# A change to a kernel

A Trainium2 kernel in Tile. Each change is traced through the code before it is run; then its result is given, and at the end why.

## The inputs

From the reference program:

~~~python
D_MODEL = 1024
BATCH = 1
SEQ = 256
DEPTH = 2
GRID_W = 64
CTX_LEN = 256
A_WIDTH = 512
A_GROUPS = 4
A_GROUP_DIM = A_WIDTH // A_GROUPS
A_CHUNK = 128
B_HEADS = 4
B_HEAD_DIM = 64
B_QK = B_HEADS * 2 * B_HEAD_DIM
B_V = B_HEADS * 2 * B_HEAD_DIM
Q_BLOCK = 128
ROPE_BASE = 10000.0
C_HEADS = 4
C_HEAD_DIM = 128
C_WIDTH = C_HEADS * C_HEAD_DIM
C_CONV = 3
GDN_CHUNK = 64
N_BRANCHES = 3
D_FF = 2816
FFN_CONV = 3
EPS = 1e-6
IN_SPLITS = (A_WIDTH, A_WIDTH, B_QK, B_QK, B_V, C_WIDTH, C_WIDTH, C_WIDTH, C_WIDTH,
             2 * C_HEADS, 2 * C_HEADS, N_BRANCHES * D_MODEL)
D_IN = sum(IN_SPLITS)
kernel_name = 'hybrid_gated_branch_diffusion_block'
~~~

The reference program's inputs, by name, type and shape:

~~~text
x: float32 [1, 256, 1024]
c: float32 [1, 1024]
ctx: float32 [1, 256, 1024]
c_ctx: float32 [1024]
w_mod: float32 [2, 1024, 6144]
b_mod: float32 [2, 6144]
norm1_g: float32 [2, 1024]
w_in: float32 [2, 1024, 7696]
sgu_norm_g: float32 [2, 4, 128]
sgu_w: float32 [2, 4, 128, 128]
sgu_b: float32 [2, 4, 128]
w_a_br: float32 [2, 512, 1024]
q_norm_g: float32 [2, 64]
k_norm_g: float32 [2, 64]
lambda_q1: float32 [2, 64]
lambda_k1: float32 [2, 64]
lambda_q2: float32 [2, 64]
lambda_k2: float32 [2, 64]
subln_g: float32 [2, 128]
w_b_br: float32 [2, 512, 1024]
conv_qkv_w: float32 [2, 3, 1536]
a_log: float32 [2, 2, 4]
dt_bias: float32 [2, 2, 4]
gdn_norm_g: float32 [2, 128]
w_c_br: float32 [2, 512, 1024]
w_o: float32 [2, 1024, 1024]
norm2_g: float32 [2, 1024]
w_up: float32 [2, 1024, 5632]
conv_ffn_w: float32 [2, 3, 5632]
w_down: float32 [2, 2816, 1024]
~~~

## The kernel

This version passes the check below. Parts that the changes do not touch are left out, as marked.

~~~python
import itertools
import math
from contextlib import ExitStack
import numpy as np
import concourse.bass as bass
import concourse.tile as tile
from concourse import mybir
F32 = mybir.dt.float32
F32R = mybir.dt.float32r
BF16 = mybir.dt.bfloat16
I32 = mybir.dt.int32
AF = mybir.ActivationFunctionType
ALU = mybir.AluOpType
AX = mybir.AxisListType
PSUM = bass.MemoryType.PSUM
L = 2
D = 1024
NT = 512
SEQ = 256
DFF = 2816
EPS = 1e-6
NEG = -30000.0
AHEAD = 300000
PO = {}
# ... lines 25 to 29 left out
NP = _o
NPP = PO["cq"][0]
CO = {}
# ... lines 33 to 37 left out
NCST = _o
NFIRST = CO["tri0"][0]
NKEEP = CO["mE"][0]
def shape_constants():
    c = np.zeros((128, NCST), np.float32)
    def put(name, a):
        s, e = CO[name]
        c[:, s:e] = np.asarray(a, np.float32).reshape(128, e - s)
# ... lines 46 to 49 left out
    same = half[:, None] == half[None, :]
# ... lines 51 to 69 left out
    put("eye4", np.tile(np.eye(32), (4, 1)))
    put("eye2", np.tile(np.eye(16), (8, 1)))
    nf = 16
# ... lines 73 to 83 left out
def host_layout(i):
# ... lines 85 to 95 left out
    def fm(a):
        l, k, m = a.shape
        return a.reshape(l, k // 128, 128, m // 128, 128).transpose(0, 3, 2, 1, 4)
# ... lines 99 to 109 left out
    o["sgub"] = f(np.broadcast_to(i["sgu_b"].reshape(L, 1, 512), (L, 128, 512)))
    pr = np.zeros((L, 128, NP), np.float32)
    def put(name, a):
        s, e = PO[name]
        pr[:, :, s:e] = a
    def cols(a):
        return a.reshape(L, -1, 128).transpose(0, 2, 1)
    def rep(a):
        return np.broadcast_to(a.reshape(L, 1, -1), (L, 128, a.reshape(L, -1).shape[1]))
# ... lines 119 to 134 left out
    o["lam"] = f(rep(np.stack([i["lambda_q1"], i["lambda_k1"], i["lambda_q2"], i["lambda_k2"]], 1)))
    o["par"] = f(pr.transpose(1, 0, 2))
    o["cst"] = shape_constants()
    return o
def steps(it, *counts):
    for n in counts:
        for _ in range(n):
            next(it, None)
        yield
def body(tc, a, out, dbg=None):
    nc = tc.nc
    es = ExitStack()
    with es:
        _Kernel(tc, a, out, es, dbg).run()
class _Kernel:
    def __init__(self, tc, a, out, es, dbg):
        self._gt = (None, None)
        self.tc, self.nc, self.a, self.out, self.dbg = tc, tc.nc, a, out, dbg or {}
        pool = lambda n, b, **k: es.enter_context(tc.tile_pool(name=n, bufs=b, **k))
        self.cp = pool("cp", 1)
        self.wp = pool("wp", 2)
        self.hp = pool("hp", 1)
        self.sp = pool("sp", 1)
        self.tp = pool("tp", 3)
        self.dp = pool("dp", 1, space=bass.MemoryType.DRAM)
        self.ps = pool("ps", 1, space=PSUM)
    def dump(self, name, ap):
        if name in self.dbg:
            self.nc.sync.dma_start(out=self.dbg[name], in_=ap)
    def slot(self, i, name, shape, dt=F32):
        return self.sp.tile(shape, dt, tag=f"S{i}", name=name)
    def tmp(self, name, shape, dt=F32, tag="t2", bufs=None):
        return self.tp.tile(shape, dt, tag=tag, name=name, **({} if bufs is None else {"bufs": bufs}))
    def small(self, name, shape, tag=None, bufs=1):
        return self.cp.tile(shape, F32, tag=tag or name, name=name, bufs=bufs)
    BANKS = {"p": 2, "g": 3, "a": 2, "b": 1}
    def bank(self, tag, name):
        return self.ps.tile([128, 512], F32, tag=tag, name=name, bufs=self.BANKS[tag])
    def C(self, name):
        s, e = CO[name]
        return self.cst0[:, s:e] if e <= NFIRST else self.cst[:, s - NFIRST:e - NFIRST]
    def P(self, l, name, j=None, n=1):
        s, e = PO[name]
        par = self.part[:, l, :] if e <= NPP else self.par[l]
        off = 0 if e <= NPP else NPP
        if j is None:
            return par[:, s - off:e - off]
        return par[:, s - off + j:s - off + j + n]
    def tt(self, out, a, b, op):
        self.nc.vector.tensor_tensor(out=out, in0=a, in1=b, op=op)
    def mul(self, out, a, b):
        self.tt(out, a, b, ALU.mult)
    def add(self, out, a, b):
        self.tt(out, a, b, ALU.add)
    def sub(self, out, a, b):
        self.tt(out, a, b, ALU.subtract)
    def ts(self, out, a, s1, s2, op0, op1):
        self.nc.vector.tensor_scalar(out=out, in0=a, scalar1=s1, scalar2=s2, op0=op0, op1=op1)
    def stt(self, out, a, s, b, op0, op1):
        self.nc.vector.scalar_tensor_tensor(out=out, in0=a, scalar=s, in1=b, op0=op0, op1=op1)
    def act(self, out, a, f, scale=1.0, bias=0.0, **k):
        self.nc.scalar.activation(out, a, f, bias=bias, scale=scale, **k)
    def mm(self, out, lhsT, rhs, start=True, stop=True, **k):
        self.nc.tensor.matmul(out, lhsT, rhs, start=start, stop=stop, **k)
    def rsqrt(self, out, src, scale, bias, chain):
        nc = self.nc
        shape = list(out.shape)
        v, t = (self.cp.tile(shape, F32, tag="rsq" + n + chain, name="rsq" + n, bufs=1) for n in "vt")
        if bias is None:
            v = src
        elif isinstance(bias, float):
            self.ts(v, src, scale, bias, ALU.mult, ALU.add)
        else:
            self.stt(v, src, scale, bias, ALU.mult, ALU.add)
        self.ts(out.bitcast(I32), v.bitcast(I32), -0.5, float(0x5F3759DF), ALU.mult, ALU.add)
        self.mul(t, out, out)
        self.mul(t, t, v)
        self.stt(t, t, -10 / 3, t, ALU.add, ALU.mult)
        self.stt(out, t, 5.0, out, ALU.add, ALU.mult)
        self.mul(t, out, out)
        self.stt(t, t, -0.5 * 0.375 ** 3, v, ALU.mult, ALU.mult)
        self.stt(out, t, 1.5 * 0.375, out, ALU.add, ALU.mult)
    def split(self, hi, lo, src):
        self.act(hi, src, AF.Copy)
        self.sub(lo, src, hi.bitcast(F32))
    def wload(self, src, n):
        r = self.wp.tile([128, n], F32, tag="wr", name="wr", bufs=3)
        self.nc.sync.dma_start(out=r, in_=src)
        return r
    def wblock(self, src, n, step):
        hi, lo = [], []
        r = self.wload(src, n)
        for s in range(0, n, step):
            m = min(step, n - s)
            h = self.wp.tile([128, m], F32R, tag="wh", name="wh", bufs=4)
            o = self.wp.tile([128, m], F32R, tag="wl", name="wl", bufs=4)
            self.split(h, o, r[:, s:s + m])
            hi.append(h)
            lo.append(o)
        return hi, lo
    def mm3(self, ps, wh, wl, xh, xl, first, last):
        self.mm(ps, wh, xh, start=first, stop=False)
        self.mm(ps, wl, xh, start=False, stop=False)
        self.mm(ps, wh, xl, start=False, stop=last)
    def proj_fm(self, src, kt, xh, xl, c0, ps):
        wh, wl = self.wblock(src, kt * 128, 512)
        for k in range(kt):
            i, s = k // 4, slice(k % 4 * 128, k % 4 * 128 + 128)
            self.mm3(ps[:, :NT - c0], wh[i][:, s], wl[i][:, s], xh[:, k, c0:], xl[:, k, c0:], k == 0, k == kt - 1)
    def first_load(self, srcs, i, j):
        r = self.wp.tile([128, 2, 512], F32, tag="wr", name="wr2", bufs=3)
        for n in range(2):
            self.nc.sync.dma_start(out=r[:, n], in_=srcs[j + n][:, 4 * i:4 * i + 4].rearrange("p k m -> p (k m)"))
        self.ahead[i, j] = r
    def first_w(self, srcs, i, js):
        w = []
        for j in js:
            if j % 2 == 0:
                if (i, j) not in self.ahead:
                    self.first_load(srcs, i, j)
                r = self.ahead.pop((i, j))
            h, o = (self.wp.tile([128, 512], F32R, tag=t, name=t, bufs=4) for t in ("wh", "wl"))
            self.split(h, o, r[:, j % 2])
            w.append((h, o))
        return w
    def proj_first(self, srcs, xh, xl, c0, pss):
        n = NT - c0
        for i in range(2):
            for j0 in range(0, len(srcs), 4):
                js = range(j0, min(j0 + 4, len(srcs)))
                if i == 0 and j0 == 0:
                    next(self.rest, None)
                w = self.first_w(srcs, i, js)
                parts = ([0, 1], [2, 3]) if i == 0 and j0 == 0 else ([0, 1, 2, 3],)
                for ks in parts:
                    if i + j0 + ks[0] > 0:
                        next(self.rest, None)
                    order = [(k, j) for k in ks for j in js]
                    if i == 1:
                        order.sort(key=lambda t: t[1])
                    for k, j in order:
                        s = slice(128 * k, 128 * k + 128)
                        kk = 4 * i + k
                        wh, wl = w[j - j0]
                        self.mm3(pss[j][:, :n], wh[:, s], wl[:, s], xh[:, kk, c0:], xl[:, kk, c0:], kk == 0, kk == 7)
    def run(self):
        nc = self.nc
        self.ahead, self.late, self.alt = {}, [], 0
        xf, N = self.start()
        xsrc = self.a["xT"]
        for l in range(L):
            last = l == L - 1
            if l > 0:
                self.load_par(l)
            hh, hl = self.norm_end(N, iter(()) if last else self.first)
            c0 = 256 if last else 0
            if not last:
# ... lines 292 to 294 left out
            N = self.ffn(l, hh, hl, xf, c0)
            if not last:
                xsrc = self.dp.tile([128, 8, NT], F32, tag="xs", name="xs")
# ... lines 298 to 301 left out
    def load_par(self, l, eng=None):
        self.par[l] = self.cp.tile([128, NP - NPP], F32, tag="par", name="par")
        (eng or self.nc.scalar).dma_start(out=self.par[l], in_=self.a["par"][:, l, NPP:])
    def start(self):
        nc = self.nc
        cT = self.cp.tile([128, 8, 2], F32, tag="cT", name="cT")
        nc.sync.dma_start(out=cT, in_=self.a["cT"])
        self.cst0 = self.cp.tile([128, NFIRST], F32, tag="cst0", name="cst0")
        nc.sync.dma_start(out=self.cst0, in_=self.a["cst"][:, :NFIRST])
        self.part = self.cp.tile([128, L, NPP], F32, tag="part", name="part")
        nc.sync.dma_start(out=self.part, in_=self.a["par"][:, :, :NPP])
        xf = self.load_x(self.a["xT"], nc.sync, 2)
        self.par = {}
        self.sc = self.cp.tile([128, 8, 32], F32, tag="scond", name="scond")
# ... lines 316 to 319 left out
        self.wm = {}
# ... lines 321 to 327 left out
        mods = self.mod_first(order)
        self.first = steps(mods, 0, 1)
        mods = steps(mods, 1, 2, 2, 2)
        N = self.norm_begin(0, 0, xf, 0, mods=mods)
# ... lines 332 to 334 left out
    def load_rest(self):
        nc = self.nc
        self.load_par(0, nc.sync)
        self.cst = self.cp.tile([128, NKEEP - NFIRST], F32, tag="cst", name="cst")
        nc.sync.dma_start(out=self.cst, in_=self.a["cst"][:, NFIRST:NKEEP])
        mk = self.tmp("mk", [128, 256])
        nc.sync.dma_start(out=mk, in_=self.a["cst"][:, NKEEP:])
        self.identb = self.cp.tile([128, 128], BF16, tag="identb", name="identb")
        nc.vector.tensor_copy(self.identb, self.C("ident"))
        self.maskb = self.cp.tile([128, 2, 128], BF16, tag="maskb", name="maskb")
        nc.vector.tensor_copy(self.maskb.rearrange("p a b -> p (a b)"), mk)
    def load_x(self, src, eng=None, step=4):
        t = [self.slot(4 + j, f"xf{j}", [128, 4, NT]) for j in range(2)]
        for j in range(2):
            for i in range(0, 4, step):
                (eng or self.nc.scalar).dma_start(out=t[j][:, i:i + step], in_=src[:, 4 * j + i:4 * j + i + step])
        return _Two(t)
    def lam(self, l):
# ... lines 353 to 355 left out
        v = lt.rearrange("p (a b d) -> p a b d", a=2, b=2)
        pr = self.tmp("lamp", [128, 2, 64])
        s = self.small("lams", [128, 2])
        self.mul(pr, v[:, :, 0], v[:, :, 1])
        nc.vector.tensor_reduce(out=s, in_=pr, axis=AX.X, op=ALU.add)
        self.act(s, s, AF.Exp)
        li = 0.8 - 0.6 * math.exp(-0.3 * l)
        t = self.nlam[l] = self.small("nlam", [128, 1])
        self.sub(t, s[:, 1:2], s[:, 0:1])
        nc.vector.tensor_scalar_add(t, t, -li)
    def mod_ahead(self, which, places):
        for (g, h), i in zip(which, places):
            self.wm[g, h] = r = self.slot(i, "wm", [128, 8, 256])
            self.nc.sync.dma_start(out=r, in_=self.a["wmod"][g, h])
    def mod_product(self, pm, r):
        for k in range(8):
            q = k % 4
            self.mm(pm[32 * q:32 * q + 32, :], self.sc[:, k, :], r[:, k], start=k < 4, stop=k >= 4)
    def mod_finish(self, l, pm, j, n):
        m4 = self.tmp("m4", [128, 128 * n])
        self.nc.vector.transpose(m4, pm)
        mv = m4.rearrange("p (j b r) -> p b j r", b=4, r=32)
        pc = self.bank("b", "pmc")
        for b in range(4):
            self.mm(pc[32 * b:32 * b + 32, 0:2 * n], self.C("eye4"), mv[:, b, :, 0:2], tile_position=(0, 32 * b))
        self.add(self.modv[l][:, j:j + n, :], pc[:, 0:2 * n].rearrange("p (j v) -> p j v", v=2),
                 self.P(l, "bmod", j, n).unsqueeze(2).to_broadcast([128, n, 2]))
    def mod(self):
        nc = self.nc
        sb = self.cp.tile([128, 2, 1024], F32, tag="scb", name="scb")
        nc.sync.dma_start(out=sb, in_=self.a["cB"])
        self.act(sb, sb, AF.Silu)
        for n in range(80):
            l, j = (0, 16 + n) if n < 32 else (1, n - 32)
            vs = (0, 1) if l == 0 or j < 16 else (1,)
            w = self.wp.tile([128, 1024], F32, tag="wm", name="wmt", bufs=1)
            nc.sync.dma_start(out=w, in_=self.a["wmt"][n])
            if n % 4 == 0:
                m4 = self.small("m4", [128, 4, 2], bufs=2)
            for v in vs:
                o = w if v else self.tmp("mj", [128, 1024], BF16)
                nc.vector.scalar_tensor_tensor(out=o, in0=w, scalar=1.0, in1=sb[:, v], op0=ALU.mult, op1=ALU.mult,
                                               accum_out=m4[:, n % 4, v:v + 1])
            if n % 4 == 3:
# ... lines 400 to 402 left out
    def more(self, n=1):
        for _ in range(n):
            next(self.mods, None)
    def mod_first(self, order):
        for g, h in order:
            pm = self.bank("g", "pmod")
            self.mod_product(pm[:, :256], self.wm.pop((g, h)))
            self.mod_finish(0, pm[:, :256], 4 * g + 2 * h, 2)
            yield
    def norm_begin(self, l, n, xf, c0, slots=(), mods=None):
        N = dict(l=l, n=n, xf=xf, c0=c0, mods=mods, s=24 * n)
        N["xn"] = _Two([self.slot(i, "xn", [128, 4, NT]) for i in slots]) if slots else xf
        N["a1"] = self.small(f"a1_{l}{n}", [128, 8, 2])
        N["hh"] = self.hp.tile([128, 8, NT], F32R, tag="hh", name="hh")
        N["hl"] = self.hp.tile([128, 8, NT], F32R, tag="hl", name="hl")
        N["sum"] = self.tmp("sqs", [128, NT - c0], tag="go", bufs=4)
        if mods is None:
            self.norm_gain(N, 0, 8, c0 // 256)
        return N
    def norm_gain(self, N, k0, k1, v=0):
        g = self.P(N["l"], "n2g" if N["n"] else "n1g", k0, k1 - k0).unsqueeze(2).to_broadcast([128, k1 - k0, 2 - v])
        self.stt(N["a1"][:, k0:k1, v:], self.modv[N["l"]][:, N["s"] + 8 + k0:N["s"] + 8 + k1, v:], 1.0, g, ALU.add,
                 ALU.mult)
    @staticmethod
    def halves(c0):
        return [(v, slice(256 * v, 256 * v + 256)) for v in range(c0 // 256, 2)]
    def norm_add(self, N, k):
        x, c0 = N["xf"], N["c0"]
        if k == 0:
            self.act(N["sum"], x[:, k, c0:], AF.Square)
        else:
            sq = self.tmp("sq", [128, NT - c0])
            self.act(sq, x[:, k, c0:], AF.Square)
            self.add(N["sum"], N["sum"], sq)
        if N["mods"] is None:
            for v, cs in self.halves(c0):
                self.nc.vector.tensor_scalar_mul(N["xn"][:, k, cs], x[:, k, cs], N["a1"][:, k, v:v + 1])
    def norm_end(self, N, fill=iter(())):
        c0, mods, hh, hl, xn, a1, s = (N[i] for i in ("c0", "mods", "hh", "hl", "xn", "a1", "s"))
        mv = self.modv[N["l"]]
        nt = (NT - c0) // 128
        halves = self.halves(c0)
        next(fill, None)
        pss = self.bank("b", "pss")
        for t in range(nt):
            self.mm(pss[:, t:t + 1], N["sum"][:, t * 128:t * 128 + 128], self.C("ones")[:, 0:1])
        rs = self.small("rs", [128, 4], bufs=2)
        self.rsqrt(rs[:, :nt], pss[:, :nt], 1.0 / D, EPS, "n")
        next(fill, None)
        pb = self.bank("a", "pb")
        for t in range(nt):
            self.mm(pb[:, 128 * t:128 * t + 128], rs[:, t:t + 1].to_broadcast([128, 128]), self.C("ident"))
        for k in range(8):
            if mods is None:
                self.mul(xn[:, k, c0:], xn[:, k, c0:], pb[:, :NT - c0])
                for v, cs in halves:
                    sh = mv[:, s + k, v:v + 1]
                    self.act(hh[:, k, cs], xn[:, k, cs], AF.Identity, bias=sh)
                    self.stt(hl[:, k, cs], xn[:, k, cs], sh, hh[:, k, cs].bitcast(F32), ALU.add, ALU.subtract)
        def rest():
            for k0 in range(0, 8, 2):
                if k0 < 4:
                    for k in (k0, k0 + 1):
                        self.mul(xn[:, k, c0:], xn[:, k, c0:], pb[:, :NT - c0])
                next(mods)
                self.norm_gain(N, k0, k0 + 2)
                for k in (k0, k0 + 1):
                    for v, cs in halves:
                        sc, sh = a1[:, k, v:v + 1], mv[:, s + k, v:v + 1]
                        if k0 < 4:
                            self.act(hh[:, k, cs], xn[:, k, cs], AF.Identity, scale=sc, bias=sh)
                            self.ts(xn[:, k, cs], xn[:, k, cs], sc, sh, ALU.mult, ALU.add)
                        else:
                            self.stt(xn[:, k, cs], xn[:, k, cs], sc, pb[:, cs], ALU.mult, ALU.mult)
                            self.act(hh[:, k, cs], xn[:, k, cs], AF.Identity, bias=sh)
                            self.stt(hl[:, k, cs], xn[:, k, cs], sh, hh[:, k, cs].bitcast(F32), ALU.add, ALU.subtract)
                    if k0 < 4:
                        self.sub(hl[:, k, c0:], xn[:, k, c0:], hh[:, k, c0:].bitcast(F32))
# ... lines 481 to 484 left out
    def mixer(self, l, hh, hl, xsrc, c0):
# ... lines 486 to 489 left out
        with self.tc.high_priority(offset=AHEAD):
            self.gdn_keys(g)
        with self.tc.high_priority(offset=AHEAD):
            U = self.gdn_solve(g)
        self.attn_project()
        with self.tc.high_priority(offset=AHEAD):
            self.gdn_intra(g)
        with self.tc.high_priority(offset=AHEAD):
# ... lines 498 to 506 left out
        with self.tc.high_priority(offset=AHEAD):
# ... lines 508 to 511 left out
        N = self.norm_begin(l, 1, xf, c0, (6, 7))
        for m in range(8):
            p = self.bank("pg"[m % 2], "pwo")
            self.proj_fm(self.a["wo"][l, m], 8, _Two(yh), _Two(yl), c0, p)
            self.resid(l, 16, m, xf, p, c0, 0.5)
            self.norm_add(N, m)
        return xf, N
    def resid(self, l, s, m, xf, p, c0, scale):
        if self._gt[0] != (l, s):
            gt = self.small("gt", [128, 8, 2], bufs=2)
            self._gt = (l, s), gt
            v = c0 // 256
            self.nc.vector.tensor_scalar_mul(gt[:, :, v:], self.modv[l][:, s:s + 8, v:], scale)
        gt = self._gt[1]
        for v in range(c0 // 256, 2):
            cs = slice(256 * v, 256 * v + 256)
            ps = slice(256 * v - c0, 256 * v - c0 + 256)
            self.stt(xf[:, m, cs], p[:, ps], gt[:, m, v:v + 1], xf[:, m, cs], ALU.mult, ALU.add)
    def parts(self, y, name, s0, s1):
        h = self.slot(s0, name + "h", [128, 4, NT], F32R)
        lo = self.slot(s1, name + "l", [128, 4, NT], F32R)
        for k in range(4):
            self.split(h[:, k, self.c0:], lo[:, k, self.c0:], y[:, k, self.c0:])
        return h, lo
# ... lines 536 to 568 left out
    def sgu(self):
# ... lines 570 to 576 left out
        wb = self.tp.tile([128, 2, 4, 128], F32, tag="gS", name="sguwb", bufs=1)
# ... lines 578 to 580 left out
        def use(gr, t0, p):
            gv = self.tmp("gv", [128, 2, 2, 128])
            self.act(gv, p.rearrange("p (t g c) -> p t g c", t=2, g=2), AF.Gelu_apprx_tanh)
            sq = self.tmp("gsq", [128, 2, 2, 128])
            self.act(sq, gv, AF.Square)
            ss = self.small("gss", [128, 2, 2], bufs=2)
            nc.vector.tensor_reduce(out=ss, in_=sq, axis=AX.X, op=ALU.add)
            self.rsqrt(ss, ss, 1.0 / 128, EPS, "s")
            self.mul(gv, gv, ss.unsqueeze(3).to_broadcast([128, 2, 2, 128]))
            self.late.append(lambda: mix(gr, t0, gv))
        def mix(gr, t0, gv):
            pm = self.bank("g", "pmix")
# ... lines 593 to 596 left out
            for g in range(2):
                G = 2 * gr + g
                mx = self.tmp("mx", [128, 2, 128])
                self.stt(mx, pv[:, g], self.P(l, "sg", G), bs[:, G].unsqueeze(1).to_broadcast([128, 2, 128]),
                         ALU.mult, ALU.add)
                d = gu[:, G, t0 * 128:t0 * 128 + 256].rearrange("p (t i) -> p t i", t=2)
                self.mul(d, d, mx)
        for gr in range(2):
            self.proj_tm(6 + gr, c0, lambda t0, p, gr=gr: use(gr, t0, p))
        self.dump(f"ya{l}", gu)
        return gu
    def proj_tm(self, g, c0, use, ahead=False):
        pairs = range(c0 // 256, 2)
        pt = {i: self.bank("p", f"ptm{i}") for i in pairs}
        for kb in range(2):
            wh, wl = self.wblock(self.a["wtm"][self.l, g, kb].rearrange("p k m -> p (k m)"), 1024, 512)
            for i in pairs:
                for tt in range(2):
                    o = pt[i][:, 256 * tt:256 * tt + 256]
                    xs = slice((2 * i + tt) * 128, (2 * i + tt) * 128 + 128)
                    for kk in range(4):
# ... lines 618 to 624 left out
        with ExitStack() as es:
            if ahead:
                es.enter_context(self.tc.high_priority(offset=AHEAD))
            for i in pairs:
                use(2 * i, pt[i])
    def flush(self):
        while self.late:
            self.late.pop(0)()
    def attn_project(self):
# ... lines 634 to 647 left out
        vB = self.slot(9, "vB", [128, 4, 512])
        self.aq, self.ak, self.av = qT, kT, vB
        self.qscale = self.small("qscale", [128, 4, 8])
        def use_qk(nm, dstT, gr):
            g, ct, st = tabs[nm]
            def use(t0, p):
                p8 = self.tmp("axq", [128, 2, 4, 64], tag="ta", bufs=3)
                self.act(p8, p.rearrange("p (t h d) -> p t h d", t=2, d=64), AF.Copy)
                sq = self.tmp("asq", [128, 2, 4, 64], tag="ta", bufs=3)
                self.act(sq, p8, AF.Square)
                ss = self.small("qkss", [128, 2, 4], bufs=2)
                nc.vector.tensor_reduce(out=ss, in_=sq, axis=AX.X, op=ALU.add)
                rs = self.small("qkrs", [128, 2, 4], bufs=2)
                self.rsqrt(rs, ss, 1.0 / 64, EPS, "q")
# ... lines 662 to 664 left out
                else:
                    xs = sq
                    self.mul(xc, p8, ct.unsqueeze(2).to_broadcast([128, 2, 4, 64]))
                    p5 = p8.rearrange("p t h (a b f) -> p t h a b f", a=2, b=2, f=16)
                    x5 = xs.rearrange("p t h (a b f) -> p t h a b f", a=2, b=2)
                    s5 = st.rearrange("p t (a b f) -> p t a b f", a=2, b=2)
                    for t in range(2):
                        for b in range(2):
                            self.mul(x5[:, t, :, :, b, :], p5[:, t, :, :, 1 - b, :],
                                     s5[:, t, :, b, :].unsqueeze(1).to_broadcast([128, 4, 2, 16]))
                    self.add(xc, xc, xs)
                if nm == "k":
                    self.mul(xc, xc, rs.unsqueeze(3).to_broadcast([128, 2, 4, 64]))
                else:
                    nc.vector.tensor_scalar_mul(self.qscale[:, t0:t0 + 2, 4 * gr:4 * gr + 4], rs, 0.125)
                pt = self.bank("a", "pqkT")
                pv = pt.rearrange("p (h t) -> p h t", h=2)
                for h in range(2):
                    for t in range(2):
                        nc.tensor.transpose(pv[:, h, 128 * t:128 * t + 128],
                                            xc[:, t, 2 * h:2 * h + 2, :].rearrange("p m d -> p (m d)"),
                                            self.C("ident"))
                self.act(dstT[:, 2 * gr:2 * gr + 2, 128 * t0:128 * t0 + 256], pv, AF.Copy)
            return use
        def one(w):
            gr = w % 2
            if w < 2:
                self.proj_tm(w, 0, use_qk("k", kT, gr), l == 0)
            elif w < 4:
                self.proj_tm(w, 0, lambda t0, p, gr=gr: self.act(
                    vB[:, t0:t0 + 2, 256 * gr:256 * gr + 256], p.rearrange("p (t c) -> p t c", t=2), AF.Copy))
            else:
                self.proj_tm(w, c0, use_qk("q", qT, gr), l == 0)
# ... lines 698 to 700 left out
    def attn_core(self):
        nc, l, c0 = self.nc, self.l, self.c0
        yb = self.slot(2, "yb", [128, 4, NT])
        gain = self.small("subg", [128, 1], bufs=2)
        li = 0.8 - 0.6 * math.exp(-0.3 * l)
        nc.vector.tensor_scalar_mul(gain, self.P(l, "sub"), 1.0 - li)
        for t in range(c0 // 128, 4):
            nk = 256 if t < 2 else 512
            nq = nk // 128
            s0 = self.small("s0", [128, 4], bufs=2)
            ss = self.small("oss", [128, 4], bufs=2)
            on = self.tmp("on", [128, 4, 128], tag="ta", bufs=3)
            for h in range(4):
                pr = self.tp.tile([128, 2, 512], F32, tag="p4", name="pr", bufs=2)
                mx = self.small("mx2", [128, 2], bufs=3)
                sm = self.small("sm2", [128, 2], bufs=3)
                qs = self.qscale[:, t, 2 * h:2 * h + 2]
                pss = []
                for m in range(2):
                    p = self.bank("a", "psc")
                    self.mm(p[:, :nk], self.aq[64 * m:64 * m + 64, h, 128 * t:128 * t + 128],
                            self.ak[64 * m:64 * m + 64, h, 0:nk])
                    nc.vector.tensor_reduce(out=mx[:, m:m + 1], in_=p[:, :nk], axis=AX.X, op=ALU.max)
                    pss.append(p)
                self.stt(mx, mx, -1.0, qs, ALU.mult, ALU.mult)
                for m in range(2):
                    self.act(pr[:, m, :nk], pss[m][:, :nk], AF.Exp, scale=qs[:, m:m + 1], bias=mx[:, m:m + 1],
                             accum_out=sm[:, m:m + 1])
                w = self.small("w1", [128, 1], bufs=3)
                nc.vector.reciprocal(w, sm[:, 1:2])
                self.stt(w, w, sm[:, 0:1], self.nlam[l], ALU.mult, ALU.mult)
                nc.vector.tensor_copy(s0[:, h:h + 1], sm[:, 0:1])
                at = pr[:, 1, :nk]
                self.stt(at, pr[:, 1, :nk], w, pr[:, 0, :nk], ALU.mult, ALU.add)
                pT = self.bank("g", "paT")
                for j in range(nq):
                    nc.tensor.transpose(pT[:, 128 * j:128 * j + 128], at[:, 128 * j:128 * j + 128], self.C("ident"))
                aT = self.tmp("aT", [128, nk], tag="ta", bufs=3)
                self.act(aT, pT[:, :nk], AF.Copy)
                po = self.bank("g", "po")
                for j in range(nq):
                    self.mm(po[:, :128], aT[:, 128 * j:128 * j + 128],
                            self.av[:, j, 128 * h:128 * h + 128], start=j == 0, stop=j == nq - 1)
                self.act(on[:, h], po[:, :128], AF.Copy)
                self.act(aT[:, :128], on[:, h], AF.Square, accum_out=ss[:, h:h + 1])
            self.mul(s0, s0, s0)
# ... lines 747 to 750 left out
            for h in range(4):
                nc.tensor.transpose(pT[:, 128 * h:128 * h + 128], on[:, h, :], self.C("ident"))
            self.act(yb[:, :, 128 * t:128 * t + 128], pT.rearrange("p (h t) -> p h t", h=4), AF.Copy,
                     scale=gain)
        self.dump(f"yb{l}", yb)
        return yb
    @staticmethod
    def cols(ap, t):
        v = ap.rearrange("p (c t) -> p c t", t=64)
        s = 4 * (t // 2)
        return v[:, s:s + 4:3, :] if t % 2 == 0 else v[:, s + 1:s + 3, :]
    def to_tiles(self, dst, src, c0, f):
        d = dst[:, c0:].rearrange("p (s c t) -> p s c t", c=4, t=64)
        v = src.rearrange("p (s c t) -> p s c t", c=4, t=64)
        self.act(d[:, :, 0:2], v[:, :, 0:4:3], f)
        self.act(d[:, :, 2:4], v[:, :, 1:3], f)
    def conv3(self, p, l, name, j, nt, dst, c0):
        w = [self.P(l, name, i * nt + j) for i in range(3)]
        n = NT - c0
        self.act(dst, p[:, :n], AF.Copy, scale=w[1])
        d = dst.rearrange("p (s t) -> p s t", t=SEQ)
        q = p[:, :n].rearrange("p (s t) -> p s t", t=SEQ)
        self.stt(d[:, :, 1:], q[:, :, :SEQ - 1], w[0], d[:, :, 1:], ALU.mult, ALU.add)
        self.stt(d[:, :, :SEQ - 1], q[:, :, 1:], w[2], d[:, :, :SEQ - 1], ALU.mult, ALU.add)
    def gdn_conv(self, j, dst, cc, ssp, p=None):
        l = self.l
        if p is None:
            self.alt += 1
            p = self.bank(("pp", "pa")[l][self.alt % 2], "pqkv")
            self.proj_fm(self.a["wfm"][l, j], 8, self.hh, self.hl, cc, p)
            self.flush()
        t = self.tmp("cv", [128, NT - cc])
        self.conv3(p, l, "cq", j, 12, t, cc)
        d = dst[:, j % 4, :]
        self.to_tiles(d, t, cc, AF.Silu)
        if ssp is not None:
            sq = self.tmp("csq", [128, NT])
            self.act(sq[:, cc:], d[:, cc:], AF.Square)
            if self.late:
                self.late.pop(0)()
            self.late.append(lambda: sums(sq))
        def sums(sq):
            if not ssp:
                ssp.append(self.bank("b", "ssp"))
            for tt in range(cc // 128, 4):
                self.mm(ssp[0][32 * tt:32 * tt + 32, 128 * (j % 4):128 * (j % 4) + 128],
                        self.C("ones")[:, 0:1].to_broadcast([128, 32]), sq[:, 128 * tt:128 * tt + 128])
    def gdn_rsqrt(self, name, ssp, t0):
        e = self.tmp("sse", [128, 512])
        self.act(e[32 * t0:], ssp[32 * t0:], AF.Copy)
        p = self.bank("b", "psq")
        for h in range(4):
            self.mm(p[:, 4 * h:4 * h + 4 - t0], e[32 * t0:, 128 * h:128 * h + 128],
                    self.C("ident")[32 * t0:, 32 * t0:128:32])
        r, v = self.small(name, [128, 4, 4]), self.small(name + "v", [128, 4, 4])
        self.nc.vector.tensor_scalar_add(v[:, t0:], p[:, 0:16].rearrange("p (h t) -> p t h", h=4)[:, 0:4 - t0], EPS)
        self.rsqrt(r[:, t0:], v[:, t0:], 1.0, None, "g")
        return r, v
    def gdn_begin(self):
        nc, l = self.nc, self.l
        g = {}
        kT = self.slot(1, "kT", [128, 4, NT])
        ssk = []
        nf = 6 if l == 0 else 4
        pk = [self.bank("pag"[j // 2], "pqkv") for j in range(nf)]
        self.proj_first([self.a["wfm"][l, j] for j in range(nf)], self.hh, self.hl, 0, pk)
        if l == 0:
            self.load_rest()
        for j in range(4):
            self.gdn_conv(j, kT, 0, ssk, pk[j])
        self.late.append(lambda: g.update(rk=self.gdn_rsqrt("rk", ssk[0], 0)))
        g.update(kT=kT, pq=pk[4:])
        return g
    def gdn_qv(self, g):
        l, c0 = self.l, self.c0
        qT = self.slot(2, "qT", [128, 4, NT])
        vT = self.slot(10, "vT", [128, 4, NT])
        ssq = []
        for j in ((4, 5, 8, 6, 9, 7, 10, 11), (8, 4, 9, 5, 10, 6, 11, 7))[l]:
            if j < 8:
# ... lines 831 to 833 left out
            if j == 7:
                self.late.append(lambda: g.update(rq=self.gdn_rsqrt("rq", ssq[0], c0 // 128)[0]))
        g.update(qT=qT, vT=vT)
        self.dump(f"qT{l}", qT)
    def gdn_beta(self, g):
        nc, l = self.nc, self.l
        pba = self.bank("p", "pba")
        wr = self.wload(self.a["wba"][l].rearrange("p k m -> p (k m)"), 128)
        w = self.wp.tile([128, 8, 2, 16], F32R, tag="wh", name="wh", bufs=4)
# ... lines 843 to 848 left out
        ba = self.tmp("ba", [128, NT])
        self.to_tiles(ba[:32, :], pba[:32, :], 0, AF.Copy)
        pbt = self.bank("g", "pbt")
        for t in range(4):
            self.mm(pbt[:, 16 * t:16 * t + 16], ba[:32, 128 * t:128 * t + 128], self.C("eye2")[:32])
        with self.tc.high_priority(offset=AHEAD):
            g.update(self.gdn_gates(pbt, *g["rk"]))
    def gdn_keys(self, g):
        nc, l, c0 = self.nc, self.l, self.c0
        kT = g["kT"]
        ktok = self.slot(4, "ktok", [128, 4, 4, 128])
        A = self.slot(3, "A", [128, 64, 4, 8])
        inT = self.slot(6, "inT", [128, 4, 2, 4, 64])
        Ax = A.rearrange("p f t (y h) -> p t y h f", y=2)
        g.update(ktok=ktok, A=A, inT=inT)
        for t in range(4):
            X = self.tmp("Xe", [128, 2, 4, 64], tag="tg", bufs=4)
# ... lines 866 to 871 left out
            self.sub(e[:, 1], gp[:, 1], pv[:, 1])
            self.act(e, e, AF.Exp)
            pk = self.bank("g", "pgram")
            KK = pk[:, 0:256].rearrange("p (h f) -> p h f", h=4)
            for h in range(4):
# ... lines 877 to 880 left out
            if t >= c0 // 128:
                self.sub(inT[:, t], self.decay(X, "bo", 0),
                         g["G"][:, t].rearrange("p (y h) -> p y h", y=2).unsqueeze(3).to_broadcast([128, 2, 4, 64]))
                self.act(inT[:, t], inT[:, t], AF.Exp)
            p = self.bank("g", "pkv")
            for h in range(4):
                nc.tensor.transpose(p[:, 128 * h:128 * h + 128], kT[:, h, 128 * t:128 * t + 128], self.C("ident"))
            self.act(ktok[:, t], p.rearrange("p (h d) -> p h d", h=4), AF.Copy)
        self.dump(f"A{l}", A)
    def decay(self, X, sums, w):
        pe = self.bank("g", "pE")
        self.mm(pe, self.C(sums), X.rearrange("p y h f -> p (y h f)"), stop=False)
        self.mm(pe, self.identb, self.mask(w), start=False, stop=True)
        return pe.rearrange("p (y h f) -> p y h f", y=2, h=4)
    def mask(self, w):
        return self.maskb[:, w].rearrange("p (y f) -> p y f", y=2).unsqueeze(2).to_broadcast([128, 2, 4, 64])
    def gdn_intra(self, g):
# ... lines 898 to 901 left out
        for t in range(4):
            p = self.bank("g", "pkv")
            for h in range(4):
                nc.tensor.transpose(p[:, 128 * h:128 * h + 128], g["vT"][:, h, 128 * t:128 * t + 128], self.C("ident"))
            self.act(vtok[:, t], p.rearrange("p (h d) -> p h d", h=4), AF.Copy)
            if t < c0 // 128:
                continue
            pk = self.bank("g", "pgram")
            QK = pk[:, 0:256].rearrange("p (h f) -> p h f", h=4)
# ... lines 911 to 915 left out
    def gdn_gates(self, pbt, rk, vk):
# ... lines 917 to 931 left out
        self.act(e, e, AF.Exp, scale=-1.0)
# ... lines 933 to 942 left out
        pair = lambda a: a.rearrange("p t (y h) -> p t y h", y=2)
# ... lines 944 to 962 left out
        G = G4[:, 0]
        eG, tail, gts = sm("eG"), sm("tail"), self.small("g_gts", [128, 2, 4, 8])
# ... lines 965 to 984 left out
    def gdn_scan(self, g, U):
        nc, l, c0 = self.nc, self.l, self.c0
        S = self.tp.tile([128, 2, 4, 128], F32, tag="gS", name="gS", bufs=1)
        res = []
        for s in range(2):
            out_s = c0 == 0 or s == 1
            o = {}
            for step in range(4):
                y = step // 2
                P = step if y == 0 else 3 - step
# ... lines 995 to 1012 left out
    def gdn_solve(self, g):
        nc, l, A = self.nc, self.l, g["A"]
        X = self.tp.tile([128, 32, 32], F32, tag="t4a", name="sX", bufs=1)
# ... lines 1016 to 1020 left out
        Lm = self.tp.tile([128, 32, 32], F32, tag="t4b", name="sL", bufs=1)
        T = self.tp.tile([128, 1024], F32, tag="t4c", name="sT", bufs=1)
# ... lines 1023 to 1031 left out
        LC = self.tp.tile([128, 32, 32], F32, tag="t4a", name="sLC", bufs=1)
        nc.vector.transpose(LC.rearrange("p i t -> p (i t)"), Lf)
        Lt = self.tp.tile([128, 32, 32], F32, tag="t4c", name="sLt", bufs=1)
        self.act(Lt, Lm.rearrange("p i c -> p c i"), AF.Copy)
        LR = self.tp.tile([128, 32, 32], F32, tag="t4b", name="sLR", bufs=1)
        nc.vector.transpose(LR.rearrange("p i t -> p (i t)"), Lt.rearrange("p c i -> p (c i)"))
        Z = self.tp.tile([128, 32, 32], F32, tag="t4c", name="sZ", bufs=1)
        Af = A.rearrange("p f t y -> p f (t y)")
        for hb in range(2):
# ... lines 1041 to 1047 left out
            for a in range(2):
                r = slice(64 * a, 64 * a + 32)
                self.act(Z[r, 16 * hb:16 * hb + 16].rearrange("p a b -> p (a b)"), pz[r, :], AF.Copy, scale=-1.0)
        U = self.slot(3, "U", [128, 4, 2, 4, 64])
        LCv = LC.rearrange("p i (t y h) -> p t y h i", t=4, y=2)
        LRv = LR.rearrange("p i (t y h) -> p t y h i", t=4, y=2)
        for a in range(2):
            for y in range(2):
                src = LCv if a == y else LRv
                for b in range(2):
                    r = slice(64 * a + 32 * b, 64 * a + 32 * b + 32)
                    self.act(U[r, :, y, :, 32 * b:32 * b + 32], src[r, :, y], AF.Copy)
                b = 1 if a == y else 0
                r = slice(64 * a + 32 * b, 64 * a + 32 * b + 32)
                nc.gpsimd.memset(U[r, :, y, :, 32 - 32 * b:64 - 32 * b], 0.0)
        for hb in range(2):
# ... lines 1064 to 1076 left out
            for a in range(2):
                for y in range(2):
                    b = 0 if a == y else 1
                    r = slice(64 * a + 32 * b, 64 * a + 32 * b + 32)
                    self.act(U[r, 2 * hb:2 * hb + 2, y, :, 32 - 32 * b:64 - 32 * b], pv[r, :, y], AF.Copy)
        for t in range(4):
            Ut = U[:, t].rearrange("p y h i -> p (y h) i")
            self.mul(Ut, Ut, g["r1"][:, t].unsqueeze(2).to_broadcast([128, 8, 64]))
        return U
    def gdn_step(self, q, U, S, t, y, first, out_s, o, P):
        nc = self.nc
        qT, ktok, vtok, inT = (q[n] for n in ("qT", "ktok", "vtok", "inT"))
        hs = slice(4 * y, 4 * y + 4)
        R = [slice(0, 64), slice(64, 128)]
        dirs = [0 if a == y else 1 for a in range(2)]
        b128 = lambda n: q[n][:, t, hs].unsqueeze(2).to_broadcast([128, 4, 128])
        rhs = vtok[:, t]
        if not first:
            pk = self.bank("g", "pkS")
            for h in range(4):
                for a in range(2):
                    self.mm(pk[R[a], 128 * h:128 * h + 128], q["kT"][:, h, 128 * t + 64 * a:128 * t + 64 * a + 64], S[:, dirs[a], h, :])
            rhs = self.tmp("rhs", [128, 4, 128], tag="tg", bufs=4)
            for h in range(4):
                self.stt(rhs[:, h], pk[:, 128 * h:128 * h + 128], q["neG"][:, t, 4 * y + h:4 * y + h + 1], vtok[:, t, h],
                         ALU.mult, ALU.add)
        V = self.bank("g", "pV")
        for h in range(4):
# ... lines 1105 to 1107 left out
        vn = self.tp.tile([128, 2, 4, 128], F32, tag="t4" + "abc"[(2 * t + y) % 3], name="vn", bufs=1)
        self.mul(vn[:, 1], V4, b128("tail"))
        if out_s:
            self.mul(vn[:, 0], V4, b128("r2"))
            if not first:
                pq = self.bank("g", "pq")
                for h in range(4):
                    for a in range(2):
                        ch = t * 128 + 64 * a
                        self.mm(pq[R[a], 128 * h:128 * h + 128], qT[:, h, ch:ch + 64], S[:, dirs[a], h, :])
            po = self.bank("g", "pgo")
            for h in range(4):
                for a in range(2):
                    self.mm(po[R[a], 128 * h:128 * h + 128], inT[R[a], t, y, h, :], vn[R[a], 0, h, :])
            po4 = po.rearrange("p (h e) -> p h e", h=4)
            if P not in o:
                o[P] = self.tp.tile([128, 4, 128], F32, tag="go", name="go", bufs=4)
                if first:
                    nc.vector.tensor_copy(o[P], po4)
                else:
                    self.mul(o[P], pq.rearrange("p (h e) -> p h e", h=4), b128("eG"))
                    self.add(o[P], po4, o[P])
            else:
                tq = self.tmp("tq", [128, 4, 128], tag="tg", bufs=4)
                self.mul(tq, pq.rearrange("p (h e) -> p h e", h=4), b128("eG"))
                self.add(o[P], po4, o[P])
                self.add(o[P], o[P], tq)
        for a in range(2):
            d = dirs[a]
            pS = self.bank("g", "pS")
            for h in range(4):
                self.mm(pS[:, 128 * h:128 * h + 128], ktok[R[a], t, h, :], vn[R[a], 1, h, :])
            if first:
                self.act(S[:, d].rearrange("p h e -> p (h e)"), pS, AF.Copy)
            else:
                for h in range(4):
                    self.stt(S[:, d, h], S[:, d, h], q["gts"][:, a, t, 4 * y + h:4 * y + h + 1],
                             pS[:, 128 * h:128 * h + 128], ALU.mult, ALU.add)
    def gdn_z(self):
        l, c0 = self.l, self.c0
        z = self.slot(3, "z", [128, 4, NT])
        for m in range(4):
            p = self.bank("p", "pj")
            self.proj_fm(self.a["wfm"][l, 12 + m], 8, self.hh, self.hl, c0, p)
            self.more(l == 0)
            self.flush()
            self.act(z[:, m, c0:], p[:, :NT - c0], AF.Silu)
        return z
    def gdn_out(self, outs, z):
        nc, l = self.nc, self.l
        for t, ot in outs:
            p = self.bank("b", "pgT")
            for h in range(4):
                nc.tensor.transpose(p[:, 128 * h:128 * h + 128], ot[:, h, :], self.C("ident"))
            pv = p.rearrange("p (h a t) -> p h a t", h=4, a=2)
            for h in range(4):
                zc = self.cols(z[:, h, :], t)
                self.stt(zc, pv[:, h], self.P(l, "gn"), zc, ALU.mult, ALU.mult)
        self.dump(f"yc{l}", z)
        return z
    def ffn(self, l, hh, hl, xf, c0):
        nc = self.nc
        n = NT - c0
        for hf in range(2):
            fh, fl = [], []
            for jj in range(11):
                j = hf * 11 + jj
                cv = []
                if j == 0:
                    ms = (0, 22, 1, 23)
                    first = {m: self.bank("pg"[m >= 22], "pup") for m in ms}
                    self.proj_first([self.a["wup"][l, m] for m in ms], hh, hl, c0,
                                    [first[m] for m in ms])
                for m in (j, 22 + j):
                    if m in first:
                        p = first[m]
                    else:
                        p = self.bank("pg"[m >= 22], "pup")
                        self.proj_fm(self.a["wup"][l, m], 8, hh, hl, c0, p)
                    t = self.tmp("fcv", [128, n], tag="ta", bufs=3)
                    self.conv3(p, l, "cf", m, 44, t, c0)
                    cv.append(t)
                if l == 0:
                    self.more()
                self.act(cv[0], cv[0], AF.Silu)
                self.mul(cv[0], cv[0], cv[1])
                if jj % 4 == 0:
                    fh.append(self.slot((1, 6, 7)[jj // 4], "fh", [128, 4, NT], F32R))
                    fl.append(self.slot((8, 2, 3)[jj // 4], "fl", [128, 4, NT], F32R))
                self.split(fh[-1][:, jj % 4, :n], fl[-1][:, jj % 4, :n], cv[0])
            if hf == 1 and l + 1 < L:
                N = self.norm_begin(l + 1, 0, xf, 0, (9, 10))
            for m in range(8):
                if l == 0:
                    self.more(1 + hf)
                p = self.bank("pg"[m % 2], "pdn")
                for k0, kn in ((0, 8), (8, 3)):
                    wh, wl = self.wblock(self.a["wdn"][l, hf, m][:, k0:k0 + kn].rearrange("p k m -> p (k m)"),
# ... lines 1206 to 1216 left out
    def __init__(self, tiles):
        self.t = tiles
    def __getitem__(self, key):
        p, k, c = key
        return self.t[k // 4][p, k % 4, c]
def kernel(**inputs):
# ... lines 1223 to 1227 left out
    for n, v in lay.items():
        arrays[f"in_{n}_dram"] = v
        aps[n] = nc.dram_tensor(f"in_{n}_dram", v.shape, mybir.dt.from_np(v.dtype), kind="ExternalInput").ap()
    out = nc.dram_tensor("out_0_dram", (128, 8, SEQ), F32, kind="ExternalOutput").ap()
# ... lines 1232 to 1237 left out
~~~

## The check

Each version is built for the chip and then run in the instruction-level simulator with its race detector on. The run must end, and the outputs must be finite and agree with the reference within bounds. A version can fail by a data race, a semaphore race, a deadlock, NaN or inf, wrong values, a read of memory that it has not written, or a refusal by the build. The simulator fills memory that was never written with NaN and refuses most reads of bytes that still belong to an earlier tile. Tile gives a tile its slot at its first write; tiles of one tag take their slots in the order in which the code first writes them, while other ready work may be reordered; a deadlock over slots is found when the kernel is built.

## Change 1, to the kernel above

~~~diff
--- before.py
+++ after.py
@@ -167,9 +167,11 @@
         return self.tp.tile(shape, dt, tag=tag, name=name, **({} if bufs is None else {"bufs": bufs}))
     def small(self, name, shape, tag=None, bufs=1):
         return self.cp.tile(shape, F32, tag=tag or name, name=name, bufs=bufs)
-    BANKS = {"p": 2, "g": 3, "a": 2, "b": 1}
+    BANKS = {"p": 2, "g": 3, "b": 1}
     def bank(self, tag, name):
         return self.ps.tile([128, 512], F32, tag=tag, name=name, bufs=self.BANKS[tag])
+    def pair(self, name):
+        return self.ps.tile([128, 2, 512], F32, tag="a", name=name, bufs=1)
     def C(self, name):
         s, e = CO[name]
         return self.cst0[:, s:e] if e <= NFIRST else self.cst[:, s - NFIRST:e - NFIRST]
@@ -449,7 +451,7 @@
         rs = self.small("rs", [128, 4], bufs=2)
         self.rsqrt(rs[:, :nt], pss[:, :nt], 1.0 / D, EPS, "n")
         next(fill, None)
-        pb = self.bank("a", "pb")
+        pb = self.bank("b", "pb")
         for t in range(nt):
             self.mm(pb[:, 128 * t:128 * t + 128], rs[:, t:t + 1].to_broadcast([128, 128]), self.C("ident"))
         for k in range(8):
@@ -677,7 +679,7 @@
                     self.mul(xc, xc, rs.unsqueeze(3).to_broadcast([128, 2, 4, 64]))
                 else:
                     nc.vector.tensor_scalar_mul(self.qscale[:, t0:t0 + 2, 4 * gr:4 * gr + 4], rs, 0.125)
-                pt = self.bank("a", "pqkT")
+                pt = self.bank("b", "pqkT")
                 pv = pt.rearrange("p (h t) -> p h t", h=2)
                 for h in range(2):
                     for t in range(2):
@@ -715,16 +717,14 @@
                 mx = self.small("mx2", [128, 2], bufs=3)
                 sm = self.small("sm2", [128, 2], bufs=3)
                 qs = self.qscale[:, t, 2 * h:2 * h + 2]
-                pss = []
+                pss = self.pair("psc")
                 for m in range(2):
-                    p = self.bank("a", "psc")
-                    self.mm(p[:, :nk], self.aq[64 * m:64 * m + 64, h, 128 * t:128 * t + 128],
+                    self.mm(pss[:, m, :nk], self.aq[64 * m:64 * m + 64, h, 128 * t:128 * t + 128],
                             self.ak[64 * m:64 * m + 64, h, 0:nk])
-                    nc.vector.tensor_reduce(out=mx[:, m:m + 1], in_=p[:, :nk], axis=AX.X, op=ALU.max)
-                    pss.append(p)
+                nc.vector.tensor_reduce(out=mx, in_=pss[:, :, :nk], axis=AX.X, op=ALU.max)
                 self.stt(mx, mx, -1.0, qs, ALU.mult, ALU.mult)
                 for m in range(2):
-                    self.act(pr[:, m, :nk], pss[m][:, :nk], AF.Exp, scale=qs[:, m:m + 1], bias=mx[:, m:m + 1],
+                    self.act(pr[:, m, :nk], pss[:, m, :nk], AF.Exp, scale=qs[:, m:m + 1], bias=mx[:, m:m + 1],
                              accum_out=sm[:, m:m + 1])
                 w = self.small("w1", [128, 1], bufs=3)
                 nc.vector.reciprocal(w, sm[:, 1:2])
@@ -776,7 +776,7 @@
         l = self.l
         if p is None:
             self.alt += 1
-            p = self.bank(("pp", "pa")[l][self.alt % 2], "pqkv")
+            p = self.bank(("pp", "pg")[l][self.alt % 2], "pqkv")
             self.proj_fm(self.a["wfm"][l, j], 8, self.hh, self.hl, cc, p)
             self.flush()
         t = self.tmp("cv", [128, NT - cc])
@@ -812,7 +812,9 @@
         kT = self.slot(1, "kT", [128, 4, NT])
         ssk = []
         nf = 6 if l == 0 else 4
-        pk = [self.bank("pag"[j // 2], "pqkv") for j in range(nf)]
+        pk = [self.bank("p", "pqkv") for _ in range(2)]
+        pa = self.pair("pqkv")
+        pk += [pa[:, 0], pa[:, 1]] + [self.bank("g", "pqkv") for _ in range(nf - 4)]
         self.proj_first([self.a["wfm"][l, j] for j in range(nf)], self.hh, self.hl, 0, pk)
         if l == 0:
             self.load_rest()
@@ -1132,17 +1134,18 @@
                 self.mul(tq, pq.rearrange("p (h e) -> p h e", h=4), b128("eG"))
                 self.add(o[P], po4, o[P])
                 self.add(o[P], o[P], tq)
-        for a in range(2):
-            d = dirs[a]
-            pS = self.bank("g", "pS")
-            for h in range(4):
-                self.mm(pS[:, 128 * h:128 * h + 128], ktok[R[a], t, h, :], vn[R[a], 1, h, :])
-            if first:
-                self.act(S[:, d].rearrange("p h e -> p (h e)"), pS, AF.Copy)
-            else:
-                for h in range(4):
-                    self.stt(S[:, d, h], S[:, d, h], q["gts"][:, a, t, 4 * y + h:4 * y + h + 1],
-                             pS[:, 128 * h:128 * h + 128], ALU.mult, ALU.add)
+        pSs = [self.bank("g", "pS") for _ in range(2)]
+        for h in range(4):
+            for a in range(2):
+                self.mm(pSs[a][:, 128 * h:128 * h + 128], ktok[R[a], t, h, :], vn[R[a], 1, h, :])
+        if first:
+            for a in range(2):
+                self.act(S[:, dirs[a]].rearrange("p h e -> p (h e)"), pSs[a], AF.Copy)
+            return
+        for h in range(4):
+            for a in range(2):
+                self.stt(S[:, dirs[a], h], S[:, dirs[a], h], q["gts"][:, a, t, 4 * y + h:4 * y + h + 1],
+                         pSs[a][:, 128 * h:128 * h + 128], ALU.mult, ALU.add)
     def gdn_z(self):
         l, c0 = self.l, self.c0
         z = self.slot(3, "z", [128, 4, NT])
~~~

### Trace

1. The diff, hunk by hunk.
- `BANKS` loses `"a": 2`; new `pair(name)` makes a PSUM tile `[128, 2, 512]` F32, tag "a", bufs 1.
- `norm_end`: `pb` moves from tag "a" to tag "b" (bufs 1).
- `use_qk`: `pqkT` moves from "a" to "b".
- `attn_core`: two `psc` banks become one pair; two reduces become one over `pss[:, :, :nk]` into `mx` [128, 2].
- `gdn_conv`: for l = 1 the alternation "pa" becomes "pg".
- `gdn_begin`: `pk` becomes two "p" banks, the two halves of a pair, then `nf - 4` "g" banks.
- `gdn_step`: the two `pS` banks are both requested first; matmuls go h outer, a inner; the evacuations interleave; `return` when `first`.

2. PSUM space. Before: p 2 + g 3 + a 2 + b 1 = 8 banks of 2 KiB. After: p 2, g 3, b 1, and "a" one slot of 2 × 512 × 4 = 4096 bytes = 2 banks. The total is 8 banks, 16 KiB per partition, exactly full. Each half begins on a multiple of 2 KiB provided the pair itself starts on a bank; all slots are whole banks, so each matmul output stays in one bank.

3. Does any caller still say `bank("a", ...)`? That would be a KeyError. The printed callers with "a" were `pb`, `pqkT`, `psc`, `("pp", "pa")[l]` and `"pag"[j // 2]`; all are altered. Omitted lines in `gdn_solve`, `gdn_scan`, `gdn_gates`, `gdn_qv`, `start`, `mod` and `attn_core` may name banks. The diff touches none of them, and they are not visible, so nothing is concluded from them.

4. `norm_end`, tag "b", one slot. Written order: `pss = self.bank("b", "pss")`, matmuls into it, `self.rsqrt(rs[:, :nt], pss[:, :nt], 1.0 / D, EPS, "n")`, whose first instruction is `ts(v, src, ...)`. Bias is a float, so `v` is a separate SBUF tile and `pss` is read once only. Then `next(fill, None)`, then `pb` in "b". The release of `pss` waits on that one `ts`, which needs only the earlier matmuls. That closes the `pss` → `pb` handover.

5. Who asks for "b" while `pb` lives? `pb`'s last readers are in `rest()` when `mods` is not None. In the first norm, l = 0, n = 0, `mods` is a generator: `mods = steps(mods, 1, 2, 2, 2)`, and `rest()` does `next(mods)` between its reads of `pb`. Each such step runs `mod_first`, which calls `mod_finish`, which has `pc = self.bank("b", "pmc")`. So "b" is asked for while `pb` still has readers to come.

6. Hand run of that norm. `order` is built in omitted lines of `start`, so its exact length is unseen; the printed counts total 0 + 1 for `self.first` and 1 + 2 + 2 + 2 for `mods`. `steps` yields after each count: `next(fill)` first does zero items, the second call does one item: `mod_finish` with `pmc` in "b" before `pb` is requested. That is safe: `pmc` is read by `self.add(...)` and released, and it follows `pss`, which has been read.
Now `pb` gets "b" at its first matmul. The `for k in range(8)` loop does nothing as `mods` is not None. `rest()` is then iterated from `proj_first` through `next(self.rest, None)`, the assignment of `self.rest` being in the omitted lines.
Trip k0 = 0: `self.mul(xn[:, 0, c0:], xn[:, 0, c0:], pb[...])`, and k = 1; then `next(mods)` does 1 item: `mod_product` into a "g" bank, the vector transpose, `pc = self.bank("b", "pmc")`, four matmuls into `pc`. This first write needs the slot of `pb`. `pb` cannot be released until all its accessors run, and the code still to come has more.
Trip k0 = 2: `self.mul(xn[:, 2, c0:], ..., pb)`, k = 3; `next(mods)` two items, two more `pmc`.
Trips k0 = 4 and 6: `self.stt(xn[:, k, cs], xn[:, k, cs], sc, pb[:, cs], ...)`, where `sc = a1[:, k, v:v + 1]`.

7. Is there a true cycle? `a1[:, 4:6]` comes from `norm_gain(N, 4, 6)`, which reads `self.modv[0][:, 8 + 4:8 + 6]`. `modv` columns are written by `mod_finish` at `j = 4 * g + 2 * h`, two at a time, from `pc`. Gain columns 12, 13 need a `pmc` executed. Before `pb`, only one item through `self.first` is done, covering at most 2 columns out of the 16 that shift and scale need (s + k and s + 8 + k, k = 0..7).
The total of items is 1 + 1 + 2 + 2 + 2 = 8, times 2 columns = 16, exactly columns 0..15. So seven items' `pmc` come after `pb`, and columns 12 and 13 cannot both belong to the single early item together with 14 and 15.
Thus the last `stt` reading `pb` (k = 6, 7) waits on `a1[:, 6:8]`, which waits on `modv` columns 14, 15, from a `pmc`; and at least one of the needed pairs (12-13 or 14-15) is written by a `pmc` that must first take tag "b" after `pb`. That `pmc` waits for the release of `pb`, which waits for the `stt`. The cycle is closed.

8. Could the scheduler escape by putting a later `pmc` before `pb`? Tiles of one tag are first written in the order of the code: `pss`, first `pmc`, `pb`, next `pmc`. Even `high_priority` does not alter that. Could `modv` have been filled otherwise before? The omitted lines of `start` include `modv`'s allocation, but `norm_gain` reads it after `next(mods)` precisely for these pairs, and writes by `mod_finish` enter the dependency of the `stt`. In the code before the change `pb` sat in "a" and `pmc` in "b", so no such wait existed.

9. Could `pb`'s tile be released in pieces? The release depends on all accessors of the tile, so the reads at k0 = 4 and 6 hold it.

10. `gdn_begin`: two "p", the pair, two "g" for l = 0. The pair is released after `gdn_conv` for j = 2, 3; "g" has 3 slots, 2 held by `pk[4:]`, one left for `pmod`. Before, `"pag"[j // 2]` gave p,p,a,a,g,g: the same load on "g". Closed by `nf - 4` = 2.

11. `use_qk`: `pqkT` in "b" is written by four transposes and read by one `act` at once. Another "b" tenant, `ssp`, lives across convolutions until `gdn_rsqrt` copies it, but whether branches interleave these is in omitted lines; undecided.

12. `attn_core`: the reduce takes `[128, 2, nk]` along X, giving `[128, 2]`, and `mx` has that shape. One PSUM input over two banks is legal for VectorE: the Trainium skill's advanced-details page says one instruction may read several banks. The Exp reads each half separately. Bufs 1 only serialises heads.

13. `gdn_step`: `pSs` holds two of three "g" slots. For each `a` the outputs are disjoint columns of a separate bank, with rows R[0] and R[1] feeding different row tiles but different banks, as the Trainium skill's PSUM page asks of row tiles. `S[:, dirs[a], h]` is updated per (a, h) once, and `return` skips only the non-first updates. `vn` and `po` are read earlier. This closes on the distinct tiles.

14. Weighing. Steps 5 to 9 give a certain fault in the first norm of layer 0: `pb` and `pmc` share the one slot of "b", and `pb`'s later reads depend on `pmc` tiles queued behind it. No schedule avoids it, and such a slot deadlock is found when the kernel is built. The possible "b" conflict of step 11 ranks below. The forecast is a deadlock found at the build.

Verdict before the run: it deadlocks (chance of passing: 4 in 100).

### Result

The version deadlocked.

~~~text
DeadlockException: Deadlock detected!
Tile pmc_207 (needed by I-208, InstMatmult from kernel.py::200) is waiting for a slot of tag 'b' of pool 'ps' (bufs=1); all of that tag's slots are held by pb_183.
Tile wh_335 (needed by I-337, InstActivation from kernel.py::198) is waiting for a slot of tag 'wh' (without tag= or offset=, a tile's tag is its name) of pool 'wp' (bufs=4); all of that tag's slots are held by wh_224, wh_228, wh_232, wh_236.
Tile m4_352 (needed by I-353, InstStreamTranspose from kernel.py::378) is waiting for a slot of tag 't2' of pool 'tp' (bufs=3); all of that tag's slots are held by m4_205, m4_275, m4_292.
Tile wr2_525 (needed by I-526, InstDMACopy from kernel.py::249) is waiting for a slot of tag 'wr' of pool 'wp' (bufs=3); all of that tag's slots are held by wr2_106, wr2_113, wr2_116.
Tile par_9109 (needed by I-9110, InstDMACopy from kernel.py::306) is waiting for a slot of tag 'par' (without tag= or offset=, a tile's tag is its name) of pool 'cp' (bufs=1); all of that tag's slots are held by par_560.
Tile wmt_1545 (needed by I-1546, InstDMACopy from kernel.py::394) is waiting for a slot of tag 'wm' of pool 'wp' (bufs=1); all of that tag's slots are held by wmt_1419.
If the tiles on a line above must be live at the same time, raise bufs= for their tag or give some of them another tag.
  line 1235, in kernel: with tile.TileContext(nc) as tc:
~~~

## Trying a fix

Steps 5 to 9 of the trace found this fault. The message's first line is their cycle: `pmc_207` waits for tag 'b' with bufs=1, held by `pb_183`. A repair must take `pb` out of "b"; "g" must still feed `pmod` beside `pk[4:]`, so half of the pair serves.

~~~diff
--- before.py
+++ after.py
@@ -452,5 +452,5 @@
         self.rsqrt(rs[:, :nt], pss[:, :nt], 1.0 / D, EPS, "n")
         next(fill, None)
-        pb = self.bank("b", "pb")
+        pb = self.pair("pb")[:, 0]
         for t in range(nt):
             self.mm(pb[:, 128 * t:128 * t + 128], rs[:, t:t + 1].to_broadcast([128, 128]), self.C("ident"))
~~~

`pb` now holds tag "a", so each `pmc` finds "b" free and the last reads of `pb` can run. PSUM stays at 8 banks. The pair of `pk[2]` and `pk[3]` waits for `pb`, but the `pmod` work needs neither, and `wh` tiles of `pk[0]` and `pk[1]` free slots for `pk[4]` and `pk[5]`. The remaining risk is `pqkT` meeting `ssp` in "b" through left-out lines, judged the smaller weight. Chance of passing: 77 in 100.

The patched version passed the check.

The run confirms that taking `pb` out of "b" ends the cycle, and that `pqkT` may stay there for this check; the patched version was not run on a chip. The try's "A repair must take `pb` out of "b"" is too strong: the cycle needs `pb` and `pmc` in the same single slot, so another tag for `pmc` could break it too, if that tag has a slot that does not wait for `pb`. The patch cures the fault for the check. It gives up some room: `pb` now holds both banks of the pair, so `pk[2]` as well as `pk[3]` waits for its last read. Apart from the `norm_end` hunk, whose line the patch replaces, the hunks of the change passed together and none is proven alone.

## Why change 1 failed

The rule that decides the case is Tile's: a slot is released only after all accessors of its tile, and tiles of one tag take their slots in the order in which the code first writes them. In the kernel before the change `pb` sat in tag "a" and `pmc` in "b", so the same interleaving of reads and `next(mods)` asked for no slot that `pb` held.

On a chip. The build stops while the instructions are being ordered, so no program exists and nothing reaches a chip.

The trace in hindsight. The forecast was right. Steps 5 to 9 decided it, and they hold.

Step 13 is false at "`vn` and `po` are read earlier" as far as `vn` goes: the `pSs` matmuls of that hunk themselves read `vn[R[a], 1, h, :]`, which is written earlier. This does not touch the verdict.

Step 6 rested partly on left-out lines for the length of `order` and for `self.rest`; the printed `steps` counts and the message bear the conclusion out. Step 3 left unseen `bank("a", ...)` calls open; the patched version keeps the shorter `BANKS`, so no executed call needs that entry. Step 11 left `ssp` against `pqkT` open; the patched version still has both in "b" and passes, so the doubt is settled for this check.

To carry over. When a tile moves to another tag, list every tile of that tag first written between its first write and its last access, generator steps included. With one slot, a remaining access that depends on one of them, directly or through other work, closes a cycle; with more slots, it does so where every slot is held by a tile whose release waits in this way.
